# A change to a kernel

A Trainium2 kernel in Tile. Each change is traced through the code before it is run; then its result is given, and at the end why.

## The inputs

From the reference program:

~~~python
D_MODEL = 1024
BATCH = 1
SEQ = 1024
DEPTH = 1
MLA_HEADS = 8
MLA_Q_LORA = 256
MLA_KV_LORA = 128
MLA_NOPE_DIM = 64
MLA_ROPE_DIM = 32
MLA_V_DIM = 64
ROPE_THETA = 10000.0
Q_BLOCK = 128
SC_DIM = 256
SC_WIDTH = 3
SSD_HEADS = 4
SSD_HEAD_DIM = 64
SSD_GROUPS = 2
SSD_STATE = 128
SSD_CONV_WIDTH = 4
SSD_CHUNK = 128
FFN_DIM = 2816
FFN_CONV_WIDTH = 3
NORM_EPS = 1e-6
MLA_QK_DIM = MLA_NOPE_DIM + MLA_ROPE_DIM
MLA_OUT = MLA_HEADS * MLA_V_DIM
SSD_DIM = SSD_HEADS * SSD_HEAD_DIM
SSD_CONV_DIM = SSD_DIM + 2 * SSD_GROUPS * SSD_STATE
SSD_IN = SSD_DIM + SSD_CONV_DIM + SSD_HEADS
IN_WIDTHS = (MLA_Q_LORA, MLA_KV_LORA, MLA_ROPE_DIM, SC_DIM, SC_DIM, SC_DIM, SSD_IN)
IN_SPLITS = tuple(int(v) for v in np.cumsum(IN_WIDTHS)[:-1])
D_IN = sum(IN_WIDTHS)
D_MIX = MLA_OUT + SC_DIM + SSD_DIM
N_HEADS_A = 4
HEAD_DIM_A = 64
W_A = N_HEADS_A * 2 * HEAD_DIM_A
N_HEADS_B = 4
HEAD_DIM_B = D_MODEL // 8
W_B = N_HEADS_B * HEAD_DIM_B
CONV_W = 4
MLSTM_CHUNK = 64
EPS = 1e-6
def setup_inputs(seed=0):
    out = dict(first_inputs(seed))
    for name, value in second_inputs(seed + 1).items():
        if name != "x":
            out[name + "_2"] = value
    return out
def setup_inputs(seed=0):
    import zlib
    import numpy as np
    out = dict(_drawn_inputs(seed))
    spreads = {}
    factors = {'norm_ffn_pre': 2.82,
     'norm_ffn_post': 11.037,
     'mla_q_norm': 8.0,
     'mla_kv_norm': 8.0,
     'ssd_conv_b': 7.781,
     'ssd_dt_bias': 22.368,
     'ssd_norm': 30.112,
     'norm_a_2': 111.666,
     'norm_b_2': 96.828,
     'ssd_a_log': 8.0,
     'ffn_conv_b': 4.972,
     'norm_post_2': 13.955}
    for name, (base, spread) in spreads.items():
        noise = np.random.default_rng([zlib.crc32(name.encode()), seed]).standard_normal(out[name].shape)
        drawn = base * np.exp(spread * noise) if base else spread * noise
        out[name] = __import__('jax').numpy.asarray(drawn.astype(out[name].dtype))
    for name, factor in factors.items():
        out[name] = (out[name] * factor).astype(out[name].dtype)
    return out
~~~

## The kernel

This version passes the check below. Parts that the changes do not touch are left out, as marked.

~~~python
import math
from contextlib import ExitStack
import numpy as np
import concourse.bass as bass
import concourse.tile as tile
from concourse import mybir
from concourse.masks import make_identity
from concourse._compat import with_exitstack
F32 = mybir.dt.float32
F32R = mybir.dt.float32r
BF16 = mybir.dt.bfloat16
I32 = mybir.dt.int32
AF = mybir.ActivationFunctionType
ALU = mybir.AluOpType
AX = mybir.AxisListType
PSUM = bass.MemoryType.PSUM
P = 128
S = 1024
D = 1024
NT = 8
EPS = 1e-6
NEG = -1e30
MLA_SCALE = 96.0 ** -0.5
INV_FREQ = [float(v) for v in (1.0 / np.power(np.float64(10000.0), np.arange(0, 32, 2) / 32.0)).astype(np.float32)]
@with_exitstack
def tile_two_blocks(ctx: ExitStack, tc: tile.TileContext, A: dict, out: bass.AP):
    nc = tc.nc
    x_in = A["x"][0]
    out2 = out[0]
    cp = ctx.enter_context(tc.tile_pool(name="const", bufs=1))
    sm = ctx.enter_context(tc.tile_pool(name="small", bufs=6))
    wp = ctx.enter_context(tc.tile_pool(name="wts", bufs=6))
    ap = ctx.enter_context(tc.tile_pool(name="arena", bufs=33))
    dp = ctx.enter_context(tc.tile_pool(name="dram", bufs=1, space=bass.MemoryType.DRAM))
    uid = [0]
    def nm(s):
        uid[0] += 1
        return f"{s}_{uid[0]}"
    def act_tile(shape, s="t", dt=F32):
        return ap.tile(shape, dt, tag="a", name=nm(s))
    def ex_tile(shape, s="ex"):
        return ap.tile(shape, F32, tag="ex", name=nm(s), bufs=4)
    def pt_tile(shape, s="pT", dt=F32):
        return ap.tile(shape, dt, tag="pT", name=nm(s), bufs=5)
    def ss_tile(shape, s="ss"):
        return ap.tile(shape, F32, tag="ssw", name=nm(s), bufs=2)
    def small(n, s="s"):
        return sm.tile([P, n], F32, tag=f"s{n}", name=nm(s))
    def mm(o, l, r, start, stop):
        nc.tensor.matmul(o, l, r, start=start, stop=stop)
    def pipeline(n, stages):
        for i in range(n + max(l for l, _ in stages)):
            for lag, f in stages:
                if 0 <= i - lag < n:
                    f(i - lag)
    ident = cp.tile([P, P], F32, name="ident")
    make_identity(nc, ident)
    identb = cp.tile([P, P], BF16, name="identb")
    nc.vector.tensor_copy(identb, ident)
# ... lines 60 to 73 left out
    def rstd_of(ss, n, inv, s="r"):
        r = small(n, s)
        nc.gpsimd.tensor_scalar(out=r, in0=ss, scalar1=inv, scalar2=EPS, op0=ALU.mult, op1=ALU.add)
        nc.gpsimd.tensor_tensor(out=r, in0=r, in1=nhalf.to_broadcast([P, n]), op=ALU.pow)
        return r
    def bcast(src_row, n, dst, eng=None):
        (eng or nc.gpsimd).dma_start(out=dst, in_=src_row.partition_broadcast(P) if len(src_row.shape) == 1 else src_row.to_broadcast([P, n]))
    def gain_tile(name, mk=None, eng=None):
        g = (mk or act_tile)([P, D], "g")
        bcast(A[name], D, g, eng)
        return g
    def hl_tile(shape, s="w", dt=F32R):
        return wp.tile(shape, dt, tag="hl", name=nm(s))
    def raw_tile(shape):
        return wp.tile(shape, F32, tag="raw", name=nm("raw"), bufs=2)
    def split(raw, hi, lo):
        nc.scalar.copy(hi, raw)
        nc.vector.tensor_tensor(out=lo, in0=raw, in1=hi.bitcast(F32), op=ALU.subtract)
    def wunit(srcs, kt, n, arena=False):
        mk = act_tile if arena else hl_tile
        raw = raw_tile([P, kt, n])
        o = 0
        for s in srcs:
            w = s.shape[1]
            nc.sync.dma_start(out=raw[:, :, o:o + w], in_=s.rearrange("(k p) n -> p k n", p=P))
            o += w
        hi, lo = mk([P, kt, n], "whi", F32R), mk([P, kt, n], "wlo", F32R)
        split(raw, hi, lo)
        return hi, lo
    class HT:
        def __init__(self):
            self.t = {}
        def put(self, hf, j):
            if (hf, j) not in self.t:
                self.t[hf, j] = (act_tile([P, 2, 512], "hh", F32R), act_tile([P, 2, 512], "hl", F32R))
            return self.t[hf, j]
        def hi(self, hf, k):
            return self.t[hf, k // 2][0][:, k % 2, :]
        def lo(self, hf, k):
            return self.t[hf, k // 2][1][:, k % 2, :]
    def norm_stages(get, gain, H, mk=None, on_pool=0):
        st = {}
        def n1(t):
            xt = get(t)
            xn = (mk or ex_tile)([P, D], "xn")
            ss = small(1)
            nc.scalar.activation(out=xn, in_=xt, func=AF.Square, accum_out=ss)
            st[t] = (xt, xn, rstd_of(ss, 1, 1.0 / D))
        def n2(t):
            xt, xn, r = st[t]
            if 0 < t < on_pool:
                nc.scalar.mul(xn, xt, r)
                nc.gpsimd.tensor_tensor(out=xn, in0=xn, in1=gain, op=ALU.mult)
            else:
                nc.vector.scalar_tensor_tensor(out=xn, in0=xt, scalar=r, in1=gain, op0=ALU.mult, op1=ALU.mult)
# ... lines 129 to 134 stand in the diff
                    nc.tensor.transpose(out=pt[:, k, :], in_=xn[:, (4 * q + k) * P:(4 * q + k + 1) * P], identity=ident)
                for j in range(2):
                    hi, lo = H.put(hf, 2 * q + j)
                    nc.scalar.copy(hi[:, :, o:o + P], pt[:, 2 * j:2 * j + 2, :])
                    nc.vector.tensor_tensor(out=lo[:, :, o:o + P], in0=pt[:, 2 * j:2 * j + 2, :],
                                            in1=hi[:, :, o:o + P].bitcast(F32), op=ALU.subtract)
        return n1, n2, n3
    def p_tr(shape=None):
        return ps.tile(shape or [P, 512], F32, tag="tp", name=nm("tp"), bufs=2)
    hooks = []
    def halfway():
        if hooks:
            hooks.pop()()
    def fm_mm(pt, w, H, kt):
        hi, lo = w
        for hf in range(2):
            if hf == 1:
                halfway()
            o = pt[:, hf * 512:(hf + 1) * 512]
            for k in range(kt):
                mm(o, hi[:, k, :], H.hi(hf, k), k == 0, False)
                mm(o, hi[:, k, :], H.lo(hf, k), False, False)
                mm(o, lo[:, k, :], H.hi(hf, k), False, k == kt - 1)
    def tm_mm(o, units, H, t):
        hf, c = t // 4, (t % 4) * P
        ks = []
        for hi, lo in units:
            for k in range(hi.shape[1]):
                ks.append((hi[:, k, :], lo[:, k, :]))
        for k, (wh, wl) in enumerate(ks):
            hh, hl = H.hi(hf, k)[:, c:c + P], H.lo(hf, k)[:, c:c + P]
            mm(o, hh, wh, k == 0, False)
            mm(o, hh, wl, False, False)
            mm(o, hl, wh, False, k == len(ks) - 1)
    def tm_weights(w, cols, kc, arena=False):
        units = []
        n = sum(c1 - c0 for c0, c1 in cols)
        k = 0
        while k < 8:
            kk = min(kc, 8 - k)
            units.append(wunit([w[k * P:(k + kk) * P, c0:c1] for c0, c1 in cols], kk, n, arena))
# ... lines 176 to 178 left out
    def p_sc():
        return ps.tile([P, 512], F32, tag="sc", name=nm("sc"), bufs=sc_bufs[0])
    def soft_scores(st, key, q, k, n, scale):
        pts, mx = [], small(2, "mx")
        for b in range(0, n, 512):
# ... lines 184 to 190 left out
            pts.append((pt, b, w))
        nb = small(1, "nb")
        nc.vector.tensor_scalar(out=nb, in0=mx[:, 0:1], scalar1=mx[:, 1:2] if n > 512 else -scale, scalar2=-scale if n > 512 else None,
                                op0=ALU.max if n > 512 else ALU.mult, **({"op1": ALU.mult} if n > 512 else {}))
        st[key] = (pts, nb)
    def soft_exp(st, key, ex, scale):
        pts, nb = st[key]
        sums = small(2, "sum")
        for i, (pt, b, w) in enumerate(pts):
            nc.scalar.activation(out=ex[:, b:b + w], in_=pt[:, 0:w], func=AF.Exp, scale=scale, bias=nb, accum_out=sums[:, i:i + 1])
        st[key] = (ex, sums, len(pts))
    def soft_rs(st, key):
        ex, sums, m = st[key]
        if m == 2:
            nc.vector.tensor_tensor(out=sums[:, 0:1], in0=sums[:, 0:1], in1=sums[:, 1:2], op=ALU.add)
        rs = small(1, "rs")
        nc.vector.reciprocal(out=rs, in_=sums[:, 0:1])
        return ex, rs
    c1 = ExitStack()
    cp1 = c1.enter_context(tc.tile_pool(name="const1", bufs=1))
    feat = cp.tile([P, 14 * 8 + 4 * 44], F32, name="feat")
    with tc.tile_pool(name="psA", bufs=3, space=PSUM) as ps:
# ... lines 213 to 224 left out
        def f_ffn(w, m):
            return feat[:, 112 + w * 44 + m:113 + w * 44 + m]
        w_in = A["w_in"][0]
        H1 = HT()
        xts = {}
        def load_x(t):
            xts[t] = ex_tile([P, D], "x")
            nc.sync.dma_start(out=xts[t], in_=x_in[t * P:(t + 1) * P, :])
        def tmp_tile(shape, s="tmp", dt=F32):
            return hl_tile(shape, s, dt) if s != 'g' else raw_tile(shape)
        posi = tmp_tile([8, P], "posi", I32)
        nc.scalar.dma_start(out=posi, in_=A["positions"].rearrange("o (t p) -> (o t) p", p=P))
        load_x(0)
        g_pre = tmp_tile([P, D], "g")
        bcast(A["norm_mix_pre"], D, g_pre, nc.sync)
        raws = []
        for k in range(4):
            raws.append(act_tile([P, 2, 420], "rawA"))
            for a_, b_, o in ((0, 416, 0), (2208, 2212, 416)):
                nc.sync.dma_start(out=raws[k][:, :, o:o + b_ - a_],
# ... lines 245 to 247 left out
        bcA = act_tile([P, 1024], "bcA")
        bcast(A["mla_q_norm"], 256, bcA[:, 0:256], nc.sync)
        bcast(A["mla_kv_norm"], 128, bcA[:, 256:384], nc.sync)
        bcast(A["ssd_norm"], 256, bcA[:, 384:640], nc.sync)
        bcast(A["ssd_dt_bias"], 4, bcA[:, 640:644], nc.sync)
        bcast(A["ssd_a_log"], 4, bcA[:, 644:648], nc.sync)
        bcast(A["ssd_d"], 4, bcA[:, 648:652], nc.sync)
        cqT = [(act_tile([P, 2, 512], "cqh", F32R), act_tile([P, 2, 512], "cql", F32R)) for _ in range(2)]
        ckT = (act_tile([P, S], "ckh", F32R), act_tile([P, S], "ckl", F32R))
# ... lines 257 to 260 left out
        n1, n2, n3 = norm_stages(lambda t: xts.pop(t), g_pre, H1, ss_tile, 8)
        trig = act_tile([P, 6, 8, 16], "trig")
        ang, rn, tt, c_tm, s_tm, ns_tm = [trig[:, i] for i in range(6)]
# ... lines 264 to 266 left out
            pt = ps.tile([P, 1024], F32, tag="p2", name=nm("pA"))
# ... lines 268 to 278 left out
        def a_nm(t):
# ... lines 280 to 283 left out
            ct, st, nst = c_tm[:, t, :], s_tm[:, t, :], ns_tm[:, t, :]
# ... lines 285 to 292 left out
        def a_tr(t):
            hf, o = t // 4, (t % 4) * P
            pt, cn, r, kr = sa.pop(t)
            p2 = p_tr()
# ... lines 297 to 300 left out
            hi, lo = cqT[hf]
            nc.scalar.copy(hi[:, :, o:o + P], pq)
            nc.vector.tensor_tensor(out=lo[:, :, o:o + P], in0=pq, in1=hi[:, :, o:o + P].bitcast(F32), op=ALU.subtract)
            hi, lo = ckT
            c0 = t * P
# ... lines 306 to 341 left out
            pt = ps.tile([P, 1024], F32, tag="p2", name="csp")
# ... lines 343 to 360 left out
            pt = ps.tile([P, 1024], F32, tag="p2", name="featp")
# ... lines 362 to 377 left out
            pt = ps.tile([P, 1024], F32, tag="p2", name=nm("pz"))
# ... lines 379 to 382 left out
        def ahead(t):
            if t + 4 < NT:
                load_x(t + 4)
            if t == 1:
                uz.extend(tm_weights(w_in, [(1184, 1440)], 4))
            if t == 5:
                rotary_q()
            if t == 7:
                params()
# ... lines 392 to 396 left out
        n1 = skip0(n1)
        n2 = skip0(n2)
        n3 = skip0(n3)
        uz = []
        pipeline(NT, [(3, a_nm), (0, n1), (1, n2), (1, n3), (2, a_mm), (1, ahead), (2, a_sq), (3, a_tr), (3, z_mm)])
        mix = {}
        def mix_alloc(j):
            mix[j] = [act_tile([P, 2, 512], "mix") for _ in range(2)]
# ... lines 405 to 411 left out
            pt = ps.tile([P, 1024], F32, tag="p2", name=nm("pfm"))
            fm_mm(pt, u, H, 8)
            return pt
        def conv_taps(acc, src, wf, width, m):
            for d in range(1, width):
                nc.vector.scalar_tensor_tensor(out=acc[:, d:S], in0=src[:, 0:S - d], scalar=wf(width - 1 - d, m),
                                               in1=acc[:, d:S], op0=ALU.mult, op1=ALU.add)
        xbc = [None] * 6
        ss_tag = ["tp", 2]
        def p_ss():
            return ps.tile([P, 512], F32, tag=ss_tag[0], name=nm("ss"), bufs=ss_tag[1])
# ... lines 423 to 426 left out
        def ssd_gates():
            bias = bcA[:, 640:644].unsqueeze(1).to_broadcast([P, 8, 4])
# ... lines 429 to 497 left out
        def s_d(i):
# ... lines 499 to 511 left out
            for e in range(2):
# ... lines 513 to 516 left out
                st = pc[:, 3 * P + e * 64:3 * P + (e + 1) * 64]
# ... lines 518 to 543 left out
        ns = len(ssteps)
        NQ = 8
        def xbc_unit(m):
            pu = fm_unit(w_in, 1440 + m * P, H1)
            acc = act_tile([P, S], "xbc")
# ... lines 549 to 552 left out
        def load_kv():
            raw = ex_tile([P, 8, 2, 64], "rawkv")
# ... lines 555 to 562 left out
        def load_q(g):
            raw = raw_tile([P, 2, 4, P])
            src = A["mla_w_q_up"][0][:, g * 384:(g + 1) * 384].rearrange("(k p) (h c) -> p k h c", p=P, c=96)
# ... lines 566 to 569 left out
            hi, lo = hl_tile([P, 2, 4, P]), hl_tile([P, 2, 4, P])
            split(raw, hi, lo)
            uq.append((hi, lo))
        def short_conv():
            for i in range(2):
# ... lines 575 to 578 left out
                ph = fm_unit(w_in, 928 + i * P, H1)
                nc.vector.tensor_tensor(out=ch, in0=ph, in1=ch, op=ALU.mult)
                acc = ex_tile([P, S], "scacc")
# ... lines 582 to 592 left out
                pt = ps.tile([P, 1024], F32, tag="p2", name=nm("big"), bufs=3)
# ... lines 594 to 621 left out
        def project_q(pr, e):
            q2 = act_tile([P, S], "q")
            h = 2 * pr + e
            hi, lo = uq[h // 4]
# ... lines 626 to 637 left out
        def at_turn(t, late, f, *a):
            turns.setdefault((t, late), []).append((f, a))
        def turn(t, late):
            for f, a in turns.pop((t, late), []):
                f(*a)
        for q in range(ns):
            fast = q < NQ
            t0 = 2 * q if fast else 2 * NQ + 4 * (q - NQ)
            st = 1 if fast else 2
            t1 = t0 + st
            t2 = t0 + 2 * st
            at_turn(t2, 1, s_d, q)
            if q == 0:
                at_turn(t0, 1, s_a, 0)
            if q + 1 < ns:
                at_turn(t2, 1, s_a, q + 1)
            at_turn(t1, 0, s_b, q)
            at_turn(t1, 1, s_c, q)
            if q >= 8:
                for j, f in enumerate((s_e, s_f, s_g)):
                    at_turn(t2 + 1 + j, 0, f, q - 8)
        cols = [1440 + m * P for m in (0, 2, 4, 1, 3, 5)] + [c0 + i * P for i in range(2) for c0 in (672, 928, 416)]
        prefetch(cols[0])
        prefetch(cols[1])
        for n_, m in enumerate((0, 2, 4)):
# ... lines 663 to 666 left out
        dense = [lambda m=m: xbc_unit(m) for m in (1, 3, 5)] + [lambda: next(sc_gen) for _ in range(6)]
        dense += [lambda: (project_v(0), project_v(1), halfway(), project_v(2), project_v(3)),
                  lambda: (project_k(0), project_q(0, 0), halfway(), project_q(0, 1))]
        for n_, f in enumerate(dense):
# ... lines 671 to 676 left out
            hooks.append(lambda: (turn(2 * n_ + 1, 0), turn(2 * n_ + 1, 1)))
# ... lines 678 to 681 left out
    with ExitStack() as ph:
        ps = ph.enter_context(tc.tile_pool(name="psB", bufs=2, space=PSUM, reuse_waits="tile"))
        def p_tp():
            return ps.tile([P, 512], F32, tag="tp", name=nm("tp"), bufs=2)
        def p_av():
            return ps.tile([P, 512], F32, tag="av", name=nm("av"), bufs=1)
        order = [7, 0, 6, 1, 5, 2, 4, 3]
        asteps = [(pr, qt) for pr in range(4) for qt in order]
        at = {}
# ... lines 691 to 694 left out
        def a_exp(i, e):
            soft_exp(at, (i, e), ex_tile([P, S]), MLA_SCALE)
# ... lines 697 to 701 left out
        def a_tp(i, e):
            pr, qt = asteps[i]
            ex = at.pop((i, e))[0]
            tl = []
            for b in range(0, qt + 1, 4):
                w = min(4, qt + 1 - b)
                tp = p_tp()
                for k in range(w):
                    nc.tensor.transpose(out=tp[:, k * P:(k + 1) * P], in_=ex[:, (b + k) * P:(b + k + 1) * P], identity=ident)
                pT = pt_tile([P, 4, P])
                eng = nc.scalar.copy if e == 0 else nc.vector.tensor_copy
                eng(pT[:, 0:w, :], tp[:, :w * P].rearrange("p (a b) -> p a b", b=P))
                tl.append(pT)
# ... lines 715 to 723 left out
        def a_out(i):
            pr, qt = asteps[i]
            o = (qt % 4) * P
            nc.scalar.copy(mix[pr // 2][qt // 4][:, pr % 2, o:o + P], at.pop(i)[:, 0:P])
# ... lines 728 to 744 left out
                a_tp(i - 1, 0)
            if i < na:
                a_exp(i, 1)
            if 0 <= i - 1 < na:
                a_tp(i - 1, 1)
            turn(i + 22, 1)
            if 0 <= i - 1 < na:
                a_av(i - 1)
            if i < 24 and i % 8 == 3:
                project_k(i // 8 + 1)
            if i < 24 and i % 8 in (4, 5):
                project_q(i // 8 + 1, i % 8 - 4)
    c1.close()
    x1d = dp.tile([S, D], F32, name="x1d")
    x2d = dp.tile([S, D], F32, name="x2d")
    with ExitStack() as ph:
        ps = ph.enter_context(tc.tile_pool(name="psC", bufs=3, space=PSUM, reuse_waits="tile"))
        def p2():
# ... lines 763 to 769 stand in the diff
                sh = [pt_tile([P, 4, P], "sh", F32R) for _ in range(2)]
                sl = act_tile([P, 8, P], "sl", F32R)
                for j in range(4):
                    m_ = mixed[j][t // 4][:, :, c]
                    h_ = sh[j // 2][:, 2 * (j % 2):2 * (j % 2) + 2, :]
                    nc.scalar.copy(h_, m_)
                    nc.vector.tensor_tensor(out=sl[:, 2 * j:2 * j + 2, :], in0=m_, in1=h_.bitcast(F32), op=ALU.subtract)
                st[t] = (sh, sl)
            def o_mm(t):
                sh, sl = st[t]
                pt = p2()
                for k in range(8):
                    ah, al = sh[k // 4][:, k % 4, :], sl[:, k, :]
                    for n in range(2):
                        o = pt[:, n * 512:(n + 1) * 512]
                        wh, wl = uo[k][0][:, 0, n * 512:(n + 1) * 512], uo[k][1][:, 0, n * 512:(n + 1) * 512]
                        mm(o, ah, wh, k == 0, False)
                        mm(o, ah, wl, False, False)
                        mm(o, al, wh, False, k == 7)
                st[t] = pt
            def o_post(t):
                pt = st[t]
                xt = ex_tile([P, D], "xr")
                nc.gpsimd.dma_start(out=xt, in_=src[t * P:(t + 1) * P, :])
                o = ex_tile([P, D], "xo")
                ss = small(1)
                nc.scalar.activation(out=o, in_=pt, func=AF.Square, accum_out=ss)
                r = rstd_of(ss, 1, 1.0 / D)
                nc.vector.scalar_tensor_tensor(out=o, in0=pt, scalar=r, in1=gain, op0=ALU.mult, op1=ALU.mult)
# ... lines 799 to 846 stand in the diff
            pts = {j: acc_t() for j in jobs}
            cols = sorted({n for _, n in jobs})
# ... lines 849 to 854 stand in the diff
                else:
                    if m % 2 == 0:
                        wh, wl = wunit([wd[m * P:(m + 2) * P, cols[0] * 512:cols[0] * 512 + 512]], 2, 512)
                    ws = {cols[0]: (wh[:, m % 2, :], wl[:, m % 2, :])}
                for hf in halves:
                    ts_ = [t for t, _ in jobs if t // 4 == hf]
                    a, b = (min(ts_) % 4) * P, (max(ts_) % 4 + 1) * P
                    if m % 2 == 0:
                        gh = gs_tile()
                        gl = gs_tile()
                        for i in range(2):
                            gg = gt[hf][m + i][i]
                            nc.scalar.copy(gh[:, i, a:b], gg[:, a:b])
                            nc.vector.tensor_tensor(out=gl[:, i, a:b], in0=gg[:, a:b], in1=gh[:, i, a:b].bitcast(F32), op=ALU.subtract)
                        last[hf] = (gh, gl)
                    gh, gl = last[hf]
                    for t, n in jobs:
                        if t // 4 != hf:
                            continue
                        c = slice((t % 4) * P, (t % 4 + 1) * P)
                        o = pts[t, n]
# ... lines 876 to 880 left out
            return pts
        def gs_tile():
            return act_tile([P, 2, 512], "gs", F32R)
        fin = {}
        def f_1(t, ys, g1):
            xt = ex_tile([P, D], "xr")
            nc.sync.dma_start(out=xt, in_=x1d[t * P:(t + 1) * P, :])
            o = ex_tile([P, D], "xo")
# ... lines 889 to 891 left out
            nc.gpsimd.tensor_tensor(out=ss[:, 0:1], in0=ss[:, 0:1], in1=ss[:, 1:2], op=ALU.add)
            fin[t] = (xt, o, rstd_of(ss[:, 0:1], 1, 1.0 / D), ys)
        def f_2(t, g1):
            xt, o, r, ys = fin[t]
            for n in range(2):
                c = slice(n * 512, (n + 1) * 512)
                nc.vector.scalar_tensor_tensor(out=o[:, c], in0=ys[n], scalar=r, in1=g1[:, c], op0=ALU.mult, op1=ALU.mult)
            (nc.gpsimd if t < 6 else nc.vector).tensor_tensor(out=o, in0=o, in1=xt, op=ALU.add)
# ... lines 900 to 902 left out
        for t in range(6):
            if t % 2 == 0:
                yt_ = act_tile([P, 2, 512], "y0")
# ... lines 906 to 909 left out
        g_fp = gain_tile("norm_ffn_post")
        g_p2 = gain_tile("norm_pre_2")
        ysv1 = {}
        for t in range(6):
            if t % 2 == 0:
                yt_ = act_tile([P, 2, 512], "y1")
            nc.vector.tensor_copy(yt_[:, t % 2, :], y1[t, 1])
            ysv1[t] = yt_[:, t % 2, :]
        n1_, m2, m3 = norm_stages(lambda t: fin[t], g_p2, H3, ss_tile, 6)
        def m1(t):
            n1_(t)
            nc.scalar.dma_start(out=x2d[t * P:(t + 1) * P, :], in_=fin[t])
        def finish_some(m):
            for lag, f in FIN:
                t, r = divmod(m - lag, 3)
# ... lines 925 to 935 left out
    w2 = A["w_in_2"][0]
# ... lines 937 to 939 left out
    c2 = ExitStack()
    cp2 = c2.enter_context(tc.tile_pool(name="const2", bufs=1, reuse_waits="tile"))
    with ExitStack() as ph:
        ps = ph.enter_context(tc.tile_pool(name="psD", bufs=2, space=PSUM, reuse_waits="tile"))
        def p_tp():
            return ps.tile([P, 512], F32, tag="tp", name=nm("tp"), bufs=2)
        def p_pj():
            return ps.tile([P, 512], F32, tag="pj", name=nm("pj"), bufs=pj_bufs[0])
        pj_bufs = [1]
        sc_bufs[0] = 5
        def fill_units(units):
            loaded = [wunit([w2[:, c0:c0 + P]], 8, P) for c0, _ in units[:1]]
            for i, (c0, sink) in enumerate(units):
                if i + 1 < len(units):
                    loaded.append(wunit([w2[:, units[i + 1][0]:units[i + 1][0] + P]], 8, P))
                hi, lo = loaded.pop(0)
                for hf in range(2):
                    o = p_sc()
                    for k in range(8):
                        mm(o, hi[:, k, :], H3.hi(hf, k), k == 0, False)
                        mm(o, hi[:, k, :], H3.lo(hf, k), False, False)
                        mm(o, lo[:, k, :], H3.hi(hf, k), False, k == 7)
# ... lines 962 to 965 left out
        bc2 = ss_tile([P, 1024], "bc2")
        bcast(A["lambda_qk_2"].rearrange("o a b -> o (a b)"), 256, bc2[:, 0:256])
        bcast(A["b_if_2"], 8, bc2[:, 256:264])
# ... lines 969 to 972 left out
        nc.vector.tensor_reduce(out=lam[:, 0:2], in_=bc2[:, 264:392].rearrange("p (a b) -> p a b", b=64), axis=AX.X, op=ALU.add)
        nc.scalar.activation(out=lam[:, 0:2], in_=lam[:, 0:2], func=AF.Exp)
        nc.vector.tensor_tensor(out=lam[:, 2:3], in0=lam[:, 1:2], in1=lam[:, 0:1], op=ALU.subtract)
        nc.vector.tensor_scalar(out=lam[:, 2:3], in0=lam[:, 2:3], scalar1=-LAM0, scalar2=None, op0=ALU.add)
# ... lines 977 to 983 left out
        bufs = []
# ... lines 985 to 998 left out
        gA, gB, u1, u2 = t32("ml_gA", P, 32), Cf[0:32, 0:P], Cf[:, P:P + 32], Cf[:, P + 32:P + 64]
# ... lines 1000 to 1070 left out
                def f(hf, o):
                    c = slice(hf * 512, (hf + 1) * 512)
                    nc.scalar.copy(a[0:64, c], o[0:64])
                    nc.vector.tensor_copy(b[64:128, c], o[64:128])
# ... lines 1075 to 1077 left out
            def f(hf, o):
                c = slice(hf * 512, (hf + 1) * 512)
                sz = pt_tile([P, 512], "sz")
                nc.scalar.activation(out=sz, in_=o, func=AF.Silu)
                nc.gpsimd.tensor_tensor(out=oaT[h][:, c], in0=oaT[h][:, c], in1=sz, op=ALU.mult)
# ... lines 1083 to 1144 left out
            on = sm.tile([P, P], F32, tag="on", name=nm("on"), bufs=2)
# ... lines 1146 to 1193 left out
        for _ in fill:
            pass
    with ExitStack() as ph:
        ps = ph.enter_context(tc.tile_pool(name="psG", bufs=2, space=PSUM, reuse_waits="tile"))
        pj_bufs[0] = 2
        def p_big():
            return ps.tile([P, 1024], F32, tag="sc", name=nm("sc"), bufs=2)
# ... lines 1201 to 1213 left out
        def fm_job(c0, sink):
            def load():
                return wunit([w2[:, c0:c0 + P]], 8, P)
            def run(u):
                hi, lo = u
# ... lines 1219 to 1246 left out
        def ml_jobs(pr, res):
            res.update(q=[None] * 2, k=[None] * 2, v=[], o=[])
            def qk_sink(nme, e, m):
                def f(pt):
                    acc = act_tile([P, S], "mlc")
                    nc.scalar.activation(out=acc, in_=pt, func=AF.Identity, scale=f_qk(3, m))
                    conv_taps(acc, pt, f_qk, 4, m)
                    nc.scalar.activation(out=acc, in_=acc, func=AF.Silu)
                    res[nme][e] = acc
# ... lines 1256 to 1274 left out
        def ml_stages(pr, R, Dm):
            st = {}
# ... lines 1277 to 1292 left out
            def s2(c):
# ... lines 1294 to 1307 left out
                for e in range(2):
                    r = c * 4 + 2 * pr + e
                    pN = pn[e]
                    if 0 < c < NT - 1:
                        nc.vector.scalar_tensor_tensor(out=C[:, e, :], in0=C[:, e, :], scalar=dec[:, r:r + 1], in1=pN[:, 260:389], op0=ALU.mult, op1=ALU.add)
                    elif c == 0:
                        nc.vector.tensor_copy(C[:, e, :], pN[:, 260:389])
                    if c > 0:
                        nc.scalar.activation(out=tin[:, e, 0:129], in_=pN[:, 130:259], func=AF.Identity, scale=win[:, r:r + 1])
                        nc.vector.tensor_tensor(out=nd[:, e, 0:129], in0=pN[:, 0:129], in1=tin[:, e, 0:129], op=ALU.add)
# ... lines 1318 to 1320 left out
                dn = sm.tile([P, 2, 2], F32, tag="dn", name=nm("dn"), bufs=3)
# ... lines 1322 to 1335 left out
                st[c] = nd
            def s3(c):
                cs = slice(c * P, (c + 1) * P)
                nd = st.pop(c)
                tq = p_tp()
                for e in range(2):
                    nc.tensor.transpose(out=tq[:, e * P:(e + 1) * P], in_=nd[:, e, 0:128], identity=ident)
                for e in range(2):
                    h = 2 * pr + e
                    nc.scalar.activation(out=hbT[h][:, cs], in_=tq[:, e * P:(e + 1) * P], func=AF.Identity, scale=f_nb(h))
            return s1, s2, s3
        def spend(gen, ns):
            for t_ in gen:
                ns -= t_
                if ns <= 0:
                    return
        def ml_steps(pr, R, Dm, fill, ns):
            s1, s2, s3 = ml_stages(pr, R, Dm)
            for c in range(NT + 2):
                if c >= 2:
                    s3(c - 2)
                if c < NT:
                    s1(c)
                spend(fill, ns)
                if 1 <= c <= NT:
                    s2(c - 1)
                spend(fill, ns)
        R0, R1, D0, D1 = {}, {}, [], []
        q0, k0, v0, o0 = ml_jobs(0, R0)
        q1, k1, v1, o1 = ml_jobs(1, R1)
        za3 = gate_job(1536, oaT, 3)
        seq = jobs(q0 + v0 + k0 + o0 + q1 + za3 + k1[:1] + o1 + k1[1:])
        dc = decays(0, D0)
        for _ in range(8):
            spend(seq, 5000)
            next(dc, None)
        while "o" not in R0 or len(R0["o"]) < 2 or R0.get("od", 0) < NT:
            spend(seq, 1)
        hbT += [act_tile([P, S], "hbT") for _ in range(2)]
        ml_steps(0, R0, D0, seq, 3000)
        dc = decays(1, D1)
        for _ in range(8):
            spend(seq, 4000)
            next(dc, None)
        for _ in seq:
            pass
        hbT += [act_tile([P, S], "hbT") for _ in range(2)]
        seq = jobs(v1 + sum([gate_job(4096, hbT, h) for h in range(2)], []))
        ml_steps(1, R1, D1, seq, 2600)
        for _ in seq:
            pass
        for _ in jobs(sum([gate_job(4096, hbT, h) for h in range(2, 4)], [])):
            pass
    c2.close()
    with ExitStack() as ph:
        ps = ph.enter_context(tc.tile_pool(name="psE", bufs=4, space=PSUM, reuse_waits="tile"))
        def split_full(tl):
            hi = act_tile([P, S], "yh", F32R)
            lo = act_tile([P, S], "yl", F32R)
            nc.scalar.copy(hi, tl)
            nc.vector.tensor_tensor(out=lo, in0=tl, in1=hi.bitcast(F32), op=ALU.subtract)
            return hi, lo
        class YT:
# ... lines 1399 to 1402 left out
            def lo(self, hf, k):
                return self.t[k][1][:, hf * 512:(hf + 1) * 512]
        mg = [[None] * 2 for _ in range(4)]
        sgs = {}
        LAG = 2
        def m_gate(br, dd):
            pg = unit2(w2, (4616, 5640)[br] + dd * P, H3)
            sgs[dd] = ex_tile([P, S], "sg")
            nc.scalar.activation(out=sgs[dd], in_=pg, func=AF.Sigmoid)
        uys = {}
        def load_y(br, dd):
            return wunit([A[("w_a_2", "w_b_2")[br]][0][:, dd * P:(dd + 1) * P]], 4, P)
        def m_out(br, dd, Y):
            if br == 0 and dd % 2 == 0:
                mg[dd // 2] = [(ss_tile if dd == 6 else ex_tile if (dd, hf) == (4, 1) else act_tile)([P, 2, 512], "mg") for hf in range(2)]
            py = p2()
            fm_mm(py, uys.pop(dd, None) or load_y(br, dd), Y, 4)
            sg = sgs.pop(dd)
            for hf in range(2):
                c = slice(hf * 512, (hf + 1) * 512)
                o = mg[dd // 2][hf][:, dd % 2, :]
                if br == 0:
                    nc.vector.tensor_tensor(out=o, in0=py[:, c], in1=sg[:, c], op=ALU.mult)
                else:
                    nc.vector.tensor_tensor(out=sg[:, c], in0=py[:, c], in1=sg[:, c], op=ALU.mult)
                    nc.gpsimd.tensor_tensor(out=o, in0=o, in1=sg[:, c], op=ALU.add)
        for br, tiles in enumerate((oaT, hbT)):
            Y = YT(tiles)
            for dd in range(8 + LAG):
                if dd < 8:
                    m_gate(br, dd)
                if dd == 8 and br == 1:
                    uys.update({d: load_y(br, d) for d in range(8 - LAG, 8)})
                    uo2 = load_out("w_out_2", 0)
# ... lines 1437 to 1443 stand in the diff
    "ssd_a_log", "ssd_d", "ssd_norm", "w_out", "ffn_w_up", "ffn_conv_w", "ffn_conv_b", "ffn_w_down", "norm_pre_2",
    "norm_post_2", "w_in_2", "b_if_2", "conv_qk_2", "lambda_qk_2", "norm_a_2", "norm_b_2", "w_a_2", "w_b_2",
    "w_out_2",
]
def kernel(**inputs):
    import concourse.bacc as _bacc
    from concourse.bass_utils import run_bass_kernel_spmd as _run
    nc = _bacc.Bacc("TRN2", target_bir_lowering=False, num_devices=1)
    arrays, args = {}, {}
    for name in _INS:
        a = np.ascontiguousarray(inputs[name])
        arrays[f"in_{name}_dram"] = a
        args[name] = nc.dram_tensor(f"in_{name}_dram", a.shape, mybir.dt.from_np(a.dtype), kind="ExternalInput").ap()
    out = nc.dram_tensor("out_0_dram", (1, S, D), F32, kind="ExternalOutput").ap()
    with tile.TileContext(nc, schedule_with_timeline_sim=True) as tc:
        tile_two_blocks(tc, args, out)
    r = _run(nc, [arrays], core_ids=[0])
    return r.results[0]["out_0_dram"]
~~~

## The check

Each version is built for the chip and then run in the instruction-level simulator with its race detector on. The run must end, and the outputs must be finite and agree with the reference within bounds. A version can fail by a data race, a semaphore race, a deadlock, NaN or inf, wrong values, a read of memory that it has not written, or a refusal by the build. The simulator fills memory that was never written with NaN and refuses most reads of bytes that still belong to an earlier tile. Tile gives a tile its slot at its first write; tiles of one tag take their slots in the order in which the code first writes them, while other ready work may be reordered; a deadlock over slots is found when the kernel is built. The race detector takes semaphore waits and drains, with what follows from them, as order. Queue order serves between TensorE's matmuls and transposes, except in the row-tile case below; on another engine it does not order a compute instruction's write after an earlier compute instruction's read, whatever the distance. It also counts as data races, when nothing orders them, two engines on one PSUM bank and 32-partition quadrant, reads included; two matmuls from different row tiles of one tiling mode into one bank and quadrant; and two Pool instructions in which different Q7 cores both read or both write the same 16 partitions, the cores being counted from each operand's start partition. A wait on an engine's compute instruction covers its earlier compute instructions. Most reads of SBUF or PSUM bytes last written under another tensor's name are refused, padding included.

## Change 1, to the kernel above

~~~diff
--- before.py
+++ after.py
@@ -129,6 +129,8 @@
         def n3(t):
             hf, o = t // 4, (t % 4) * P
             xn = st.pop(t)[1]
+            if callable(H):
+                return H(t, xn)
             for q in range(2):
                 pt = p_tr([P, 4, P])
                 for k in range(4):
@@ -763,7 +765,7 @@
             return ps.tile([P, 1024], F32, tag="p2", name=nm("p2"))
         def load_out(wname, k0):
             return [wunit([A[wname][0][k * P:(k + 1) * P, :]], 1, 1024, arena=k >= k0) for k in range(8)]
-        def out_proj(mixed, uo, gain, src, dst, extra):
+        def out_proj(mixed, uo, gain, src, dst, extra, order, late=()):
             st = {}
             def o_split(t):
                 c = slice((t % 4) * P, (t % 4 + 1) * P)
@@ -799,48 +801,204 @@
                 nc.vector.tensor_tensor(out=o, in0=o, in1=xt, op=ALU.add)
                 nc.gpsimd.dma_start(out=dst[t * P:(t + 1) * P, :], in_=o)
                 st[t] = o
-            pipeline(NT, extra(lambda t: st.pop(t)) + [(0, o_split), (1, o_mm), (1, o_post)])
-        uo = load_out("w_out", 3)
-        g_post = gain_tile("norm_mix_post", ss_tile)
-        g_ffn = gain_tile("norm_ffn_pre", ss_tile)
-        H2 = HT()
-        def to_ffn(get):
-            n1, n2, n3 = norm_stages(get, g_ffn, H2)
-            return [(3, n2), (3, n3), (2, n1)]
-        out_proj(mix, uo, g_post, x_in, x1d, to_ffn)
-        wu = A["ffn_w_up"][0]
-        gt = [[None] * 22, [None] * 22]
+            pipeline(NT, [(lag, lambda i, f=f: f(order[i])) for lag, f in extra(lambda t: st.pop(t)) + [(0, o_split), (1, o_mm), (1, o_post)] + late])
         def unit2(w, c0, H):
             u = wunit([w[:, c0:c0 + P]], 8, P)
             pt = p2()
             fm_mm(pt, u, H, 8)
             return pt
-        def taps(pt, wf, bf, m, width):
-            acc = ex_tile([P, S], "acc")
-            nc.scalar.activation(out=acc, in_=pt, func=AF.Identity, scale=wf(width - 1, m), bias=bf)
-            conv_taps(acc, pt, wf, width, m)
-            return acc
+        uo = load_out("w_out", 3)
+        g_post = gain_tile("norm_mix_post", ss_tile)
+        g_ffn = gain_tile("norm_ffn_pre", ss_tile)
+        HB = {}
+        xp = ph.enter_context(tc.tile_pool(name="ffn_x", bufs=1))
+        def block_put(key, j):
+            if (key, j) not in HB:
+                HB[key, j] = (act_tile([P, 2, 512], "hh", F32R), act_tile([P, 2, 512], "hl", F32R))
+            return HB[key, j]
+        def block_split(key, j, src, c):
+            hi, lo = block_put(key, j)
+            nc.scalar.copy(hi[:, :, c], src)
+            nc.vector.tensor_tensor(out=lo[:, :, c], in0=src, in1=hi[:, :, c].bitcast(F32), op=ALU.subtract)
+        T1 = {}
+        def to_blocks(t, xn):
+            c = slice((t % 4) * P, (t % 4 + 1) * P)
+            pts = []
+            for q in range(2):
+                pt = p_tr([P, 4, P])
+                for k in range(4):
+                    nc.tensor.transpose(out=pt[:, k, :], in_=xn[:, (4 * q + k) * P:(4 * q + k + 1) * P], identity=ident)
+                pts.append(pt)
+            for j in range(2):
+                v1, v2 = [pt[:, 2 * j:2 * j + 2, :] for pt in pts]
+                if t >= 4:
+                    if j not in T1:
+                        T1[j] = raw_tile([P, 2, 512])
+                    nc.scalar.copy(T1[j][:, :, c], v1)
+                    block_split("22", j, v2, c)
+                    t3 = pt_tile([P, 2, P], "t3")
+                    nc.vector.tensor_tensor(out=t3, in0=v2, in1=T1[j][:, :, c], op=ALU.subtract)
+                    block_split("T3", j, t3, c)
+                else:
+                    block_split("11", j, v1, c)
+                    nc.vector.tensor_tensor(out=T1[j][:, :, c], in0=T1[j][:, :, c], in1=v1, op=ALU.subtract)
+                    block_split("21", j, v2, c)
+        def to_ffn(get):
+            n1, n2, n3 = norm_stages(get, g_ffn, to_blocks)
+            return [(2, lead), (3, lead), (3, n2), (3, n3), (2, n1)]
+        wu = A["ffn_w_up"][0]
+        T2 = []
+        def blocks(c):
+            f = lambda key, j: [x.bitcast(F32)[:, :, c] for x in HB[key, j]]
+            tt = lambda eng, o, x, y, op: eng.tensor_tensor(out=o, in0=x, in1=y, op=op)
+            for j in range(2):
+                if j == len(T2):
+                    T2.append(ex_tile([P, 2, 512], "T2"))
+                (h2, l2), t1, t2 = f("22", j), T1[j][:, :, c], T2[j][:, :, c]
+                block_split("T1", j, t1, c)
+                tt(nc.vector, t2, h2, t1, ALU.subtract)
+                tt(nc.vector, t2, t2, l2, ALU.add)
+                block_split("T2", j, t2, c)
+                h2, l2 = f("21", j)
+                tt(nc.gpsimd, t2, h2, t2, ALU.subtract)
+                tt(nc.gpsimd, t2, t2, l2, ALU.add)
+                block_split("T4", j, t2, c)
+        raws, lhs_of = {}, {}
+        def load_pair(p):
+            raws[p] = {}
+            for q, c0 in ((1, p * P), (3, 2816 + p * P)):
+                r = act_tile([P, 8, P], "raw")
+                nc.sync.dma_start(out=r, in_=wu[:, c0:c0 + P].rearrange("(k p) n -> p k n", p=P))
+                raws[p][q], raws[p][q + 1] = r[:, 0:4, :], r[:, 4:8, :]
+        def sums(p, names, eng=None):
+            a11, a12, a21, a22 = [raws[p][q] for q in (1, 2, 3, 4)]
+            for n in names:
+                x, y, op = {"S1": (a21, a22, ALU.add), "S2": (raws[p].get("S1"), a11, ALU.subtract), "S3": (a11, a21, ALU.subtract),
+                            "S4": (a12, raws[p].get("S2"), ALU.subtract)}[n]
+                raws[p][n] = xp.tile([P, 4, P], F32, name=n) if p == 1 and n == "S1" else pt_tile([P, 4, P], n)
+                (eng or nc.gpsimd).tensor_tensor(out=raws[p][n], in0=x, in1=y, op=op)
+        def lhs(p, n):
+            x = raws[p][{1: 1, 2: 2, 4: 4, 5: "S1", 6: "S2", 7: "S3", 3: "S4"}[n]]
+            w = hl_tile([P, 2, 4, P], "w")
+            nc.scalar.copy(w[:, 0], x)
+            nc.vector.tensor_tensor(out=w[:, 1], in0=x, in1=w[:, 0].bitcast(F32), op=ALU.subtract)
+            lhs_of[p, n] = w
+        RHS = {1: "11", 2: "21", 3: "22", 4: "T4", 5: "T1", 6: "T2", 7: "T3"}
+        ug, uu, tu = {}, {}, {}
+        def product(p, n, pt):
+            w = lhs_of.pop((p, n))
+            for k in range(4):
+                h, l = HB[RHS[n], k // 2]
+                h, l = h[:, k % 2, :], l[:, k % 2, :]
+                mm(pt, w[:, 0, k, :], h, k == 0, False)
+                mm(pt, w[:, 0, k, :], l, False, False)
+                mm(pt, w[:, 1, k, :], h, False, k == 3)
+            if p not in ug and n in (2, 3):
+                ug[p] = u_tile("ug")
+            if n == 7:
+                uu[p] = u_tile("uu")
+            if n == 1:
+                tu[p] = raw_tile([P, 512])
+            if p in ug:
+                g1, g2 = ug[p][:, 0:512], ug[p][:, 512:]
+            if p in uu:
+                u1, u2 = uu[p][:, 0:512], uu[p][:, 512:]
+            u = tu.get(p)
+            add = lambda o, x: nc.vector.tensor_tensor(out=o, in0=pt, in1=x, op=ALU.add)
+            if n == 3:
+                nc.scalar.copy(g2, pt)
+            elif n == 7:
+                nc.scalar.copy(u2, pt)
+            elif n == 1:
+                nc.scalar.copy(u, pt)
+            elif n == 2:
+                add(g1, u)
+            elif n == 6:
+                add(u, u)
+                nc.gpsimd.tensor_tensor(out=u2, in0=u2, in1=u, op=ALU.add)
+            elif n == 4:
+                add(u1, u2)
+            else:
+                add(u, u)
+                add(u2, u2)
+                nc.gpsimd.tensor_tensor(out=g2, in0=g2, in1=u, op=ALU.add)
+        ucount = [0]
+        def u_tile(n):
+            ucount[0] += 1
+            return (ss_tile if ucount[0] % 3 == 0 else ex_tile)([P, S], n)
+        NP, AHEAD = 22, 3
+        due = []
+        seq = [(p, n) for ns in ((3, 7), (1, 2), (6, 4, 5)) for p in range(2) for n in ns]
+        seq += [(p, n) for p in range(2, NP) for n in (3, 7, 1, 2, 6, 4, 5)]
+        ALL = ("S1", "S2", "S4", "S3")
+        def ahead(p, n):
+            lhs(p, n)
+            if n == 3 and 0 < p < NP - 1:
+                load_pair(p + 1)
+            if n == 6 and 0 < p < NP - 1:
+                sums(p + 1, ALL)
+        def step(pt):
+            if len(seq) > AHEAD:
+                ahead(*seq[AHEAD])
+            p, n = seq.pop(0)
+            product(p, n, pt)
+            return p, n
+        def lead(t):
+            if t == 3:
+                pt = p2()
+                for e in range(2):
+                    step(pt[:, e * 512:(e + 1) * 512])
+        def lead_loads(t):
+            if t == 3:
+                for p in range(2):
+                    load_pair(p)
+                sums(0, ALL, nc.vector)
+                for x in seq[:2]:
+                    ahead(*x)
+                sums(1, ALL, nc.vector)
+                for x in seq[2:AHEAD]:
+                    ahead(*x)
+        out_proj(mix, uo, g_post, x_in, x1d, to_ffn, (4, 5, 6, 7, 0, 1, 2, 3), [(1, lead_loads)])
+    gd = [dp.tile([P, S], F32, name=f"gd{m}") for m in range(22)]
+    gt = [[None] * 22, [None] * 22]
+    with ExitStack() as ph:
+        ps = ph.enter_context(tc.tile_pool(name="psU", bufs=8, space=PSUM, reuse_waits="tile"))
+        acc = {}
+        def taps(p, which):
+            u, m = (ug.pop(p), p) if which == 0 else (uu.pop(p), 22 + p)
+            a = acc[p, which] = u_tile("acc")
+            nc.scalar.activation(out=a, in_=u, func=AF.Identity, scale=f_ffn(2, m), bias=f_ffn(3, m))
+            conv_taps(a, u, f_ffn, 3, m)
+        def gated(p):
+            ag, au = acc.pop((p, 0)), acc.pop((p, 1))
+            nc.scalar.activation(out=ag, in_=ag, func=AF.Silu)
+            nc.gpsimd.tensor_tensor(out=au, in0=ag, in1=au, op=ALU.mult)
+            nc.sync.dma_start(out=gd[p], in_=au)
+        blocks(slice(0, 3 * P))
+        blocks(slice(3 * P, 4 * P))
+        while seq:
+            p, n = step(ps.tile([P, 512], F32, tag="m", name=nm("m")))
+            if due:
+                due.pop(0)()
+            if n == 5:
+                due += [lambda p=p: taps(p, 1), lambda p=p: taps(p, 0), lambda: None, lambda p=p: gated(p)]
+        for f in due:
+            f()
+    wd = A["ffn_w_down"][0]
+    H3 = HT()
+    with ExitStack() as ph:
+        ps = ph.enter_context(tc.tile_pool(name="psF", bufs=2, space=PSUM, reuse_waits="tile"))
         def g_tile(i, hf):
             if hf == 0 and i >= 9:
                 return [pt_tile([P, 512], "g") for _ in range(2)]
             mk = act_tile if hf == 1 or i < 6 else ss_tile if i < 8 else ex_tile
             t_ = mk([P, 2, 512], "g")
             return [t_[:, 0, :], t_[:, 1, :]]
-        for m in range(22):
-            ag = taps(unit2(wu, m * P, H2), f_ffn, f_ffn(3, m), m, 3)
-            nc.scalar.activation(out=ag, in_=ag, func=AF.Silu)
-            au = taps(unit2(wu, 2816 + m * P, H2), f_ffn, f_ffn(3, 22 + m), 22 + m, 3)
-            if m % 2 == 0:
-                for hf in range(2):
-                    gt[hf][m] = gt[hf][m + 1] = g_tile(m // 2, hf)
+        def load_g(i):
             for hf in range(2):
-                c = slice(hf * 512, (hf + 1) * 512)
-                eng = nc.vector if hf == 0 else nc.gpsimd
-                eng.tensor_tensor(out=gt[hf][m][m % 2], in0=ag[:, c], in1=au[:, c], op=ALU.mult)
-        wd = A["ffn_w_down"][0]
-        H3 = HT()
-    with ExitStack() as ph:
-        ps = ph.enter_context(tc.tile_pool(name="psF", bufs=2, space=PSUM, reuse_waits="tile"))
+                gt[hf][2 * i] = gt[hf][2 * i + 1] = g_tile(i, hf)
+                for e in range(2):
+                    nc.sync.dma_start(out=gt[hf][2 * i][e], in_=gd[2 * i + e][:, hf * 512:(hf + 1) * 512])
         def acc_t():
             return ps.tile([P, 512], F32, tag="acc", name=nm("acc"), bufs=6)
         def down_pass(jobs, hook=None):
@@ -849,6 +1007,9 @@
             halves = sorted({t // 4 for t, _ in jobs})
             last = {}
             for m in range(22):
+                for i in (range(3) if m == 0 else [m // 2 + 2]):
+                    if i < 11 and gt[0][2 * i] is None:
+                        load_g(i)
                 if len(cols) == 2:
                     wh, wl = wunit([wd[m * P:(m + 1) * P, :]], 1, 1024)
                     ws = {n: (wh[:, 0, n * 512:(n + 1) * 512], wl[:, 0, n * 512:(n + 1) * 512]) for n in cols}
@@ -1437,7 +1598,7 @@
                 if dd >= LAG:
                     m_out(br, dd - LAG, Y)
         g_o2 = gain_tile("norm_post_2")
-        out_proj(mg, uo2, g_o2, x2d, out2, lambda get: [])
+        out_proj(mg, uo2, g_o2, x2d, out2, lambda get: [], range(NT), [])
 _INS = [
     "x", "positions", "norm_mix_pre", "norm_mix_post", "norm_ffn_pre", "norm_ffn_post", "w_in", "mla_q_norm",
     "mla_w_q_up", "mla_kv_norm", "mla_w_kv_up", "sc_conv_w", "ssd_conv_w", "ssd_conv_b", "ssd_dt_bias",
~~~

### Trace

1. Hunks in diff order.
   - `n3`: a callable `H` receives `(t, xn)`.
   - `out_proj`: gains `order` and `late`.
   - Main hunk: the up projection becomes seven half-size products per pair of 128-column units.
     - Arena tag `a` (33 slots): keys 11, 21, 22, T1 to T4, and raw weights.
     - Other tags: `raw` (2) for T1 and `tu`; `ex` (4) and `ssw` (2) for T2, `u_tile`, acc; `pT` (5) for t3 and the sums; `hl` (6) for lhs.
     - New storage: pool `ffn_x` with one 2 KiB tile, PSUM pool psU (8 banks), 22 DRAM tiles `gd`.
   - `down_pass`: loads g lazily.
   - Last call: passes `range(NT), []`.

2. Algebra. A11 and A12 are the gate columns over the two k halves, A21 and A22 the up columns. B11, B12, B21, B22 are k half by token half.
   - `to_blocks`, t>=4: T1 holds B12, "22" is B22, T3 = B22-B12. For t<4, T1 becomes B12-B11.
   - `blocks`: `t2 = h2 - t1`, plus l2, gives T2 = B22-T1. Then T4 = B21-T2, the negative of the usual operand, and n=4 adds where the usual form subtracts.
   - Sums: S1=A21+A22, S2=S1-A11, S3=A11-A21, S4=A12-S2.
   - `product`: g1=M1+M2; u=M1+M6; u2=M7+u; u1=u2+M4; then u+=M5, u2+=M5, g2=M3+u. These are C11, C21, C22 and C12. n=4 reads u2 before n=5 alters it. The values close.

3. Pipeline order. `order` is 4..7, 0..3, so t=3 is i=7. `lead_loads` (lag 1) runs in iteration 8 after `o_mm` and `o_post`. `lead` runs in iterations 9 and 10 with two steps each: (0,3),(0,7),(1,3),(1,7). These read only "22" and "T3", filled by t=4..7 by iteration 6. `blocks` comes after n3 of t=3, so products 1, 2, 6, 4, 5 find full right sides. All reads are of written bytes.

4. Arena, 33 slots. By iteration 7 the four `mix` tiles of half 1 have had their last `o_split` (i=3). Live: 4 mix + 10 from uo (k=3..7, hi and lo) + 8 ("22","T3") + 8 ("11","21") + 2 `sl` = 32.
   After iteration 8 mix and uo are finished. `load_pair` 0, 1 and 2 add 6 to 16. Do the 12 tiles of T1, T2, T4 make 34? The four lead steps have run `ahead` through seq index 6, so lhs(0,1), lhs(0,2) and all p=0 sums have been issued, and the gate tile of pair 0 is free. 16+5+12 = 33, exactly enough, with every release earlier in the code. Pair 3 loads at step 11, after lhs(0,4), lhs(1,2) and lhs(1,4). Steady: 28+4 = 32.

5. `ex`, 4 slots. At `lead` in iteration 9 the live tiles are xo(6), xn(6), xo(7), then ug[0]. uu[0] needs a slot released by n2 of i=6, which the code writes later. Is this a cycle? n2 writes the already allocated xn and reads xo; it does not depend on uu[0], so it is ready work and may go ahead. xn(7) then needs n3 of i=6, which takes PSUM, T1 and HB tiles and no new `ex` slot. uu[1] likewise waits for n2 of i=7.
   Then ug[0], uu[0], uu[1] leave one slot for T2. T2[1] needs T2[0] released, and T2[0] is last used in the second `blocks` call, j=0. Those instructions touch "22", "21", T1[0], T2[0] and HB tiles allocated in the first call; none needs T2[1]. T2[0] can finish first. No cycle.

6. `u_tile`, every third in `ssw`. ug[1] is the third: g_post had its last use in iteration 8, so one slot is free. acc(0,1) is fifth, in `ex`; acc(0,0) sixth, in `ssw` beside ug[1]. For p=3 the order is ug3 `ex`, acc(2,1) `ssw`, uu3 `ex`, acc(2,0) `ex`; with ug2 that is four in `ex`. `taps` then frees ug2. The bounds hold.

7. `pT`, 5 slots. sums(0) takes 4; lhs(0,3) and lhs(0,7) free S4 and S3. sums(1) takes three, because S1 of p=1 is in `xp`: 2+3 = 5. sums(2) runs at (1,6), after lhs(0,5), lhs(0,6) and lhs(1,6), and takes 4. Later S1(p) plus four is 5. Before that, t3 and two sets of `sh` rotate with readers that do not wait on later tiles.

8. `raw` and `hl`. T1[0] and T1[1] hold both raw slots from t=4 until `blocks`; no `wunit` runs between. tu[0] and tu[1] come after `blocks`, and tu[2] after (0,5). At most four lhs tiles are live, and uo's six hl tiles end at the last `o_mm`.

9. Lifetime of S1 for p=1. `xp = ph.enter_context(...)` belongs to the psC stack, which closes before `gd = ...`. lhs(1,5) is index 13 and is issued at step index 10, inside psU, so `raws[1]["S1"]` is read after its pool has closed. Who can overwrite the bytes? psU and psF are PSUM pools; the next SBUF pool printed is `const2`, opened after the down projection. The release of a tile depends on all its accessors, and a later pool over these bytes has to wait for it. If the builder objects to a late access, the build refuses; the printed lines do not show that it does. This stays open as the main risk.

10. Legality and PSUM. Pool operands in `product`, `blocks` and `gated` are all SBUF; the Trainium skill's PSUM page forbids GpSimd there. Vector adds take one PSUM input, `pt`, the limit that page sets. Each product fills one bank, with start on k=0 only. psC uses 6+2 banks and psU 8. Each lead half has its own bank. F32R tiles come from scalar copies and vector subtracts written as F32R.

11. `gd` and down pass. `gated(p)` stores [P,S]; `load_g(i)` reads `gd[2*i+e]` by halves into `gt[hf][2*i][e]`, and `gt[hf][m+i][i]` reads the same. At m=0 i=0..2 load, and at m=16 i=10 loads, four units early. Pair tiles: 17 arena, 2 `ssw`, 1 `ex`, 4 `pT`. The 22 `gd` tiles carry distinct names in a one-buffer pool, as `x1d` and `x2d` there do. Names `ahead`, `raws` and `seq` are rebound only after their earlier visible uses.

12. Space grows by 2 KiB after const1 was released; the total cannot be formed.

13. Weighing. The algebra, slot counts and PSUM use close, the arena at exactly 33. The riskiest access is lhs(1,5) reading the `xp` tile after its pool closes; no other SBUF pool opens before that read, and the release waits for every accessor. The forecast is a pass, with a refusal or a stale read from that tile as the alternative.

Verdict before the run: it passes the check (chance of passing: 62 in 100).

### Result

The version passed the check.

## Why change 1 passed

A near version deadlocked:

~~~text
DeadlockException: Deadlock detected!
Tile S_1199_5615 (needed by I-5619, InstTensorTensor from kernel.py::880) is waiting for a slot of tag 'pT' of pool 'arena' (bufs=5); all of that tag's slots are held by S_1190_5598, S_1191_5599, S_1196_5612, S_1197_5613, S_1198_5614.
[cut]
~~~

From that version to this one (the hunks that bear on the fault; 9 others are left out):

~~~diff
--- before.py
+++ after.py
@@ -812,4 +812,5 @@
         g_ffn = gain_tile("norm_ffn_pre", ss_tile)
         HB = {}
+        xp = ph.enter_context(tc.tile_pool(name="ffn_x", bufs=1))
         def block_put(key, j):
             if (key, j) not in HB:
@@ -868,17 +866,18 @@
         raws, lhs_of = {}, {}
         def load_pair(p):
-            raws[p] = []
-            for c0 in (p * P, 2816 + p * P):
+            raws[p] = {}
+            for q, c0 in ((1, p * P), (3, 2816 + p * P)):
                 r = act_tile([P, 8, P], "raw")
                 nc.sync.dma_start(out=r, in_=wu[:, c0:c0 + P].rearrange("(k p) n -> p k n", p=P))
-                raws[p] += [r[:, 0:4, :], r[:, 4:8, :]]
+                raws[p][q], raws[p][q + 1] = r[:, 0:4, :], r[:, 4:8, :]
+        def sums(p, names, eng=None):
+            a11, a12, a21, a22 = [raws[p][q] for q in (1, 2, 3, 4)]
+            for n in names:
+                x, y, op = {"S1": (a21, a22, ALU.add), "S2": (raws[p].get("S1"), a11, ALU.subtract), "S3": (a11, a21, ALU.subtract),
+                            "S4": (a12, raws[p].get("S2"), ALU.subtract)}[n]
+                raws[p][n] = xp.tile([P, 4, P], F32, name=n) if p == 1 and n == "S1" else pt_tile([P, 4, P], n)
+                (eng or nc.gpsimd).tensor_tensor(out=raws[p][n], in0=x, in1=y, op=op)
         def lhs(p, n):
-            a11, a12, a21, a22 = raws[p][:4]
-            if n == 3:
-                S1, S2, S3, S4 = [pt_tile([P, 4, P], "S") for _ in range(4)]
-                for o, x, y, op in ((S1, a21, a22, ALU.add), (S2, S1, a11, ALU.subtract), (S3, a11, a21, ALU.subtract), (S4, a12, S2, ALU.subtract)):
-                    nc.gpsimd.tensor_tensor(out=o, in0=x, in1=y, op=op)
-                raws[p] += [S1, S2, S3, S4]
-            x = raws[p][{1: 0, 2: 1, 4: 3, 5: 4, 6: 5, 7: 6, 3: 7}[n]]
+            x = raws[p][{1: 1, 2: 2, 4: 4, 5: "S1", 6: "S2", 7: "S3", 3: "S4"}[n]]
             w = hl_tile([P, 2, 4, P], "w")
             nc.scalar.copy(w[:, 0], x)
@@ -928,4 +927,41 @@
             ucount[0] += 1
             return (ss_tile if ucount[0] % 3 == 0 else ex_tile)([P, S], n)
+        NP, AHEAD = 22, 3
+        due = []
+        seq = [(p, n) for ns in ((3, 7), (1, 2), (6, 4, 5)) for p in range(2) for n in ns]
+        seq += [(p, n) for p in range(2, NP) for n in (3, 7, 1, 2, 6, 4, 5)]
+        ALL = ("S1", "S2", "S4", "S3")
+        def ahead(p, n):
+            lhs(p, n)
+            if n == 3 and 0 < p < NP - 1:
+                load_pair(p + 1)
+            if n == 6 and 0 < p < NP - 1:
+                sums(p + 1, ALL)
+        def step(pt):
+            if len(seq) > AHEAD:
+                ahead(*seq[AHEAD])
+            p, n = seq.pop(0)
+            product(p, n, pt)
+            return p, n
+        def lead(t):
+            if t == 3:
+                pt = p2()
+                for e in range(2):
+                    step(pt[:, e * 512:(e + 1) * 512])
+        def lead_loads(t):
+            if t == 3:
+                for p in range(2):
+                    load_pair(p)
+                sums(0, ALL, nc.vector)
+                for x in seq[:2]:
+                    ahead(*x)
+                sums(1, ALL, nc.vector)
+                for x in seq[2:AHEAD]:
+                    ahead(*x)
+        out_proj(mix, uo, g_post, x_in, x1d, to_ffn, (4, 5, 6, 7, 0, 1, 2, 3), [(1, lead_loads)])
+    gd = [dp.tile([P, S], F32, name=f"gd{m}") for m in range(22)]
+    gt = [[None] * 22, [None] * 22]
+    with ExitStack() as ph:
+        ps = ph.enter_context(tc.tile_pool(name="psU", bufs=8, space=PSUM, reuse_waits="tile"))
         acc = {}
         def taps(p, which):
@@ -939,20 +975,8 @@
             nc.gpsimd.tensor_tensor(out=au, in0=ag, in1=au, op=ALU.mult)
             nc.sync.dma_start(out=gd[p], in_=au)
-        NP, AHEAD = 22, 3
-        due = []
-        seq = [(p, n) for ns in ((3, 7), (1, 2), (6, 4, 5)) for p in range(2) for n in ns]
-        seq += [(p, n) for p in range(2, NP) for n in (3, 7, 1, 2, 6, 4, 5)]
-        load_pair(0)
-        load_pair(1)
-        for x in seq[:AHEAD]:
-            lhs(*x)
         blocks(slice(0, 3 * P))
         blocks(slice(3 * P, 4 * P))
-        for i, (p, n) in enumerate(seq):
-            if n == 2 and 0 < p < NP - 1:
-                load_pair(p + 1)
-            if i + AHEAD < len(seq):
-                lhs(*seq[i + AHEAD])
-            product(p, n)
+        while seq:
+            p, n = step(ps.tile([P, 512], F32, tag="m", name=nm("m")))
             if due:
                 due.pop(0)()
~~~

The tightest place is tag `pT` with 5 slots, because pairs 0 and 1 are interleaved in `seq`. When pair 1's sums are made, only lhs(0,3) and lhs(0,7) have run, so S1 and S2 of pair 0 stay held until lhs(0,5) and lhs(0,6).

In the near version, `if n == 3:` in `lhs` wrote four more S tiles there. S1, S2 and S3 of pair 1 filled the tag. S4 of pair 1 then waited for a slot, while lhs(1,3) needed S4. The `w` tiles of lhs(0,6) and lhs(0,5) share tag `hl` and are first written after that of lhs(1,3), so neither S1 nor S2 of pair 0 could be released.

The message fits this. S_1199_5615 waits. The holders S_1190_5598 and S_1191_5599 are likely pair 0's S1 and S2, and S_1196_5612, S_1197_5613 and S_1198_5614 pair 1's S1 to S3.

Here `xp.tile([P, 4, P], F32, name=n) if p == 1 and n == "S1"` keeps one tile outside the tag: 2 + 3 = 5. `sums(p + 1, ALL)` at n == 6 later needs S1 plus four, again 5. The rule, tiles of a tag written in code order within `bufs`, comes from the check's text and the message.

On a chip. No chip run of this version is shown, and a pass in the simulator leaves that open.

The trace in hindsight. The forecast was right. Step 7 decided it: it counted "2+3 = 5" with S1 of pair 1 in `xp`, the very count that the near version exceeds by one. Recounted: arena 16+5+12 = 33 and 28+4 = 32; `ex` four with ug2, ug3, uu3 and acc(2,0); g tiles 17, 2, 1 and 4. Step 9 left open whether lhs(1,5), index 13 issued at step index 10, may read the `xp` tile after its pool closes; the pass settles that for this build. Step 13 ranked that access as riskiest, while the near run shows the `pT` slots were where it broke. Step 12 formed no space total, and the build settles that it fits.

To carry over. When work on two units is interleaved over one slot tag, count at each first write the tiles whose last reader comes later in the code. Check that the reader freeing a slot does not itself stand behind the tile that waits, through another tag's order.
